# A change to a kernel

A Trainium2 kernel in Tile. Each change is traced through the code before it is run; then its result is given, and at the end why.

## The inputs

From the reference program:

~~~python
D_MODEL = 1024
BATCH = 1
SEQ = 512
DEPTH = 2
GRID_W = 64
CTX_LEN = 256
MIX_WIDTH = D_MODEL
RET_WIDTH = MIX_WIDTH // 2
POOL_WIDTH = MIX_WIDTH - RET_WIDTH
RET_HEADS = 4
RET_HEAD_DIM = RET_WIDTH // RET_HEADS
RET_CHUNK = 128
POOL_WINDOWS = (2, 4, 8, 16)
POOL_GROUPS = len(POOL_WINDOWS)
POOL_GROUP_DIM = POOL_WIDTH // POOL_GROUPS
IN_PROJ_WIDTH = 4 * RET_WIDTH + POOL_WIDTH
IN_PROJ_SPLITS = (RET_WIDTH, 2 * RET_WIDTH, 3 * RET_WIDTH, 4 * RET_WIDTH)
N_GROUPS = 4
EXPERTS_PER_GROUP = 8
N_EXPERTS = N_GROUPS * EXPERTS_PER_GROUP
TOP_K = 2
EXPERT_FF = D_MODEL // 2
MOE_BLOCK = 128
ROPE_BASE = 10000.0
NORM_EPS = 1e-6
kernel_name = "hybrid_retention_pool_hmoe_dit"
_drawn_inputs = setup_inputs
def setup_inputs(seed: int = 0) -> dict:
    key = jax.random.key(seed)
    ks = jax.random.split(key, 24)
    f32 = jnp.float32
    def nrm(k, shape, scale):
        return jax.random.normal(k, shape, f32) * scale
    gamma0 = 1.0 - 2.0 ** (-5.0 - np.arange(RET_HEADS, dtype=np.float32))
    logit0 = jnp.asarray(np.log(gamma0 / (1.0 - gamma0)), f32)
    return {
        "x": nrm(ks[0], (BATCH, SEQ, D_MODEL), 1.0),
        "c": nrm(ks[1], (BATCH, D_MODEL), 1.0),
        "ctx": nrm(ks[2], (BATCH, CTX_LEN, D_MODEL), 1.0),
        "c_ctx": nrm(ks[3], (D_MODEL,), 1.0),
        "ada_w": nrm(ks[4], (DEPTH, D_MODEL, 6 * D_MODEL), 0.5 * D_MODEL ** -0.5),
        "ada_b": nrm(ks[5], (DEPTH, 6 * D_MODEL), 0.02),
        "norm1_g": 1.0 + nrm(ks[6], (DEPTH, D_MODEL), 0.1),
        "w_in": nrm(ks[7], (DEPTH, D_MODEL, IN_PROJ_WIDTH), D_MODEL ** -0.5),
        "decay_fwd": logit0[None, :] + nrm(ks[8], (DEPTH, RET_HEADS), 0.05),
        "decay_bwd": logit0[None, :] + nrm(ks[9], (DEPTH, RET_HEADS), 0.05),
        "pool_w": nrm(ks[10], (DEPTH, POOL_GROUPS, POOL_GROUP_DIM, POOL_GROUP_DIM), POOL_GROUP_DIM ** -0.5),
        "pool_scale": 1.0 + nrm(ks[11], (DEPTH, POOL_WIDTH), 0.1),
        "w_out": nrm(ks[12], (DEPTH, MIX_WIDTH, D_MODEL), MIX_WIDTH ** -0.5),
        "norm2_g": 1.0 + nrm(ks[13], (DEPTH, D_MODEL), 0.1),
        "router_g_w": nrm(ks[14], (DEPTH, D_MODEL, N_GROUPS), D_MODEL ** -0.5),
        "router_g_b": nrm(ks[15], (DEPTH, N_GROUPS), 0.01),
        "router_e_w": nrm(ks[16], (DEPTH, D_MODEL, N_EXPERTS), D_MODEL ** -0.5),
        "router_e_b": nrm(ks[17], (DEPTH, N_EXPERTS), 0.01),
        "exp_w_gate": nrm(ks[18], (DEPTH, N_EXPERTS, D_MODEL, EXPERT_FF), D_MODEL ** -0.5),
        "exp_w_up": nrm(ks[19], (DEPTH, N_EXPERTS, D_MODEL, EXPERT_FF), D_MODEL ** -0.5),
        "exp_w_down": nrm(ks[20], (DEPTH, N_EXPERTS, EXPERT_FF, D_MODEL), EXPERT_FF ** -0.5),
        "final_norm_g": 1.0 + nrm(ks[21], (D_MODEL,), 0.1),
    }
def setup_inputs(seed=0):
    import zlib
    import numpy as np
    out = dict(_drawn_inputs(seed))
    spreads = {}
    factors = {'router_g_b': 32.017, 'router_e_b': 6.64}
    for name, (base, spread) in spreads.items():
        noise = np.random.default_rng([zlib.crc32(name.encode()), seed]).standard_normal(out[name].shape)
        drawn = base * np.exp(spread * noise) if base else spread * noise
        out[name] = __import__('jax').numpy.asarray(drawn.astype(out[name].dtype))
    for name, factor in factors.items():
        out[name] = (out[name] * factor).astype(out[name].dtype)
    return out
~~~

## The kernel

This version passes the check below. Parts that the changes do not touch are left out, as marked.

~~~python
import math
from contextlib import ExitStack
import concourse.bass as bass
import concourse.tile as tile
from concourse import mybir
from concourse._compat import with_exitstack
F32 = mybir.dt.float32
F16 = mybir.dt.float16
BF16 = mybir.dt.bfloat16
I32 = mybir.dt.int32
U32 = mybir.dt.uint32
AF = mybir.ActivationFunctionType
ALU = mybir.AluOpType
AX = mybir.AxisListType
ET = mybir.EngineType
D = 1024
NLAT = 512
NCTX = 256
DEPTH = 2
H = 4
KC = 8
NE = 32
FF = 512
CAP = 96
WS = 64.0
IWS = 1.0 / WS
VS = 1024.0
EPS = 1e-6
KSC = 128.0 ** -0.5
WINS = (2, 4, 8, 16)
# ... lines 31 to 36 stand in the diff
@with_exitstack
def kernel_body(ctx: ExitStack, tc: tile.TileContext, a: dict, out: bass.AP):
    nc = tc.nc
    pc = ctx.enter_context(tc.tile_pool(name="const", bufs=1))
    pg = ctx.enter_context(tc.tile_pool(name="g", bufs=NG))
    prw = ctx.enter_context(tc.tile_pool(name="r", bufs=NR))
    pw = ctx.enter_context(tc.tile_pool(name="w", bufs=10))
    ps_ = ctx.enter_context(tc.tile_pool(name="s", bufs=6))
    pp = ctx.enter_context(tc.tile_pool(name="p", bufs=8, space=bass.MemoryType.PSUM))
    pd = ctx.enter_context(tc.tile_pool(name="d", bufs=1, space=bass.MemoryType.DRAM))
    ctx.enter_context(tc.manual_schedule())
    def G(shape, dt, name):
        return pg.tile(shape, dt, name=name, tag="G")
    def R(shape, dt, name):
        return prw.tile(shape, dt, name=name, tag="R")
    def W(shape, dt, name="wt"):
        return pw.tile(shape, dt, name=name, tag="W")
    def S(shape, dt=F32, name="st"):
        return ps_.tile(shape, dt, name=name, tag="S")
    def P(shape, name="pt"):
        return pp.tile(shape, F32, name=name, tag="P")
    V, A, Q, T = nc.vector, nc.scalar, nc.gpsimd, nc.tensor
    modr = [pd.tile([4, 2, D], F32, name=f"modr{l}") for l in range(DEPTH)]
    xs = [pd.tile([6 * 128, D], F32, name=f"xs{l}") for l in range(DEPTH)]
    items = []
    def ada_item(l, s, c):
        if s == 0:
            return ("ada", l, s, c), a["ada0"][l, c], [128, 4, 512]
        return ("ada", l, s, c), a["ada_w"][l, :, 2048:4096].rearrange("(p c) f -> p c f", c=KC)[:, c, :], [128, 2048]
    def mod_item(l, sec, q):
        return ("mod", l, sec, q), a["ada_w"][l, :, sec * D:(sec + 1) * D].rearrange(
            "(p c) f -> p c f", c=KC)[:, 2 * q:2 * q + 2, :], [128, 2, D]
    def win_item(l, g, hf):
        return ("win", l, g, hf), a["w_in"][l, g, hf * 512:(hf + 1) * 512, :].rearrange(
            "(c p) f -> p c f", p=128), [128, 4, 512]
    def wout_item(l, n, hf):
        return ("wout", l, n, hf), a["w_out"][l, hf * 512:(hf + 1) * 512, n * 512:(n + 1) * 512].rearrange(
            "(c p) f -> p c f", p=128), [128, 4, 512]
    def exp_item(l, e, m, hf):
        if m < 2:
            src = a[("exp_w_gate", "exp_w_up")[m]][l, e, hf * 512:(hf + 1) * 512, :].rearrange(
                "(c p) f -> p c f", p=128)
            return ("exp", l, e, m, hf), src, [128, 4, 512]
        src = a["exp_w_down"][l, e, hf * 256:(hf + 1) * 256, :].rearrange("(c p) f -> p c f", p=128)
        return ("exp", l, e, m, hf), src, [128, 2, 1024]
    MATS = [4, 0, 1, 2, 3]
    pk = [ada_item(0, 1, c) for c in range(KC)] + [ada_item(1, 0, c) for c in range(KC)]
    mk = [mod_item(0, s, q) for s in (4, 5) for q in range(4)]
    ada_plan = [[[] for _ in range(20)]]
    for n in ADA_PE:
        ada_plan[0][n].append(pk.pop(0))
    for n in ADA_DVE:
        ada_plan[0][n].append(mk.pop(0))
    assert not pk and not mk
    mk = [(1, s, q) for s in range(2, 6) for q in range(4)]
    ada_plan.append([[mod_item(*mk[n - 4])] if n > 3 else [] for n in range(20)])
    for l in range(DEPTH):
        if l:
            items += [win_item(l, g, hf) for g in (4, 0) for hf in range(2)]
        else:
            for n in (0, 1, "w0", 2, 3, "w1", 4, 5, 6, 7):
                items.append(win_item(0, 4, int(n[1])) if isinstance(n, str) else ada_item(0, 0, n))
        for n in range(20):
            mi, sub = divmod(n, 4)
            if sub < 2 and l <= mi < 4:
                items.append(win_item(l, MATS[mi + 1], sub))
            if mi == 4 and sub >= 2:
                items.append(wout_item(l, 0, sub - 2))
            items += ada_plan[l][n]
        items += [wout_item(l, 1, 0), wout_item(l, 1, 1)]
        ex = [exp_item(l, e, m, hf) for e in range(NE) for m in range(3) for hf in range(2)]
        items += ex[:2]
        items += ex[2:]
    st = {"nl": 0, "ng": 0, "depth": 4}
    raws = {}
    def pump():
        while st["nl"] < len(items) and st["nl"] - st["ng"] < st["depth"]:
            key, src, shape = items[st["nl"]]
            t = R(shape, F32, "raw")
            nc.sync.dma_start(out=t, in_=src)
            raws[key] = t
            st["nl"] += 1
    def get(*key):
        assert items[st["ng"]][0] == key, (items[st["ng"]][0], key)
        if key not in raws:
            st["depth"] = max(st["depth"], 1)
            pump()
        t = raws.pop(key)
        st["ng"] += 1
        return t
    cf = pc.tile([128, a["cf"].shape[1]], F32, name="cf")
    cvt = pc.tile([128, 80], F32, name="cv")
# ... lines 129 to 131 left out
    sel = pc.tile([128, KC, 32], F32, name="sel")
# ... lines 133 to 138 left out
    for j in range(2):
        t = G([128, 2, D], F32, "x")
        nc.sync.dma_start(out=t, in_=x_src[j * 256:(j + 1) * 256, :].rearrange("(t p) d -> p t d", p=128))
        xt.append(t)
    nc.sync.dma_start(out=cf[:, 0:CF0], in_=a["cf"][:, 0:CF0])
    st["depth"] = 5
# ... lines 145 to 154 left out
    iot32 = cslice(32)
# ... lines 156 to 164 left out
    par = pc.tile([128, a["par"].shape[1]], F32, name="par")
# ... lines 166 to 170 left out
    ones_c = pc.tile([128, 1], F32, name="ones_c")
    V.memset(ones_c, 1.0 / 128.0)
    mhalf = pc.tile([128, 8], F32, name="mhalf")
    V.memset(mhalf, -0.5)
    ones32 = pc.tile([128, 32], F32, name="ones32")
    V.memset(ones32, 1.0)
    ones16 = pc.tile([128, 128], F16, name="ones16")
    V.memset(ones16, 1.0)
    tri16 = pc.tile([128, 128], F16, name="tri16")
    zero16 = pc.tile([1, 4 * CAP], F16, name="zero16")
    V.memset(zero16, 0.0)
    dpos = pc.tile([128, 128], F32, name="dpos")
    dneg = pc.tile([128, 128], F32, name="dneg")
    lg = pc.tile([128, 16], F32, name="lg")
    nlg = pc.tile([128, 16], F32, name="nlg")
    lg128 = pc.tile([128, 16], F32, name="lg128")
    cdec = pc.tile([128, 16], F32, name="cdec")
    kdec = pc.tile([128, 16], F32, name="kdec")
    def decay_tables():
        lgx = pc.tile([128, 4, 16], F32, name="lgx")
        u, z, z2, acc = (lgx[:, i, :] for i in range(4))
        V.tensor_scalar(u, dec, -1.0, None, op0=ALU.mult)
        V.tensor_tensor(u, u, dec, op=ALU.max)
        A.activation(u, u, AF.Exp, scale=-1.0)
        V.tensor_scalar(z, u, 2.0, None, op0=ALU.add)
        V.reciprocal(z, z)
        V.tensor_tensor(z, z, u, op=ALU.mult)
        V.tensor_tensor(z2, z, z, op=ALU.mult)
# ... lines 199 to 204 left out
        V.tensor_tensor(acc, acc, z, op=ALU.mult)
        V.tensor_scalar(lg, dec, 0.0, None, op0=ALU.min)
        V.scalar_tensor_tensor(lg, acc, -2.0, lg, op0=ALU.mult, op1=ALU.add)
        V.tensor_scalar(nlg, lg, -1.0, None, op0=ALU.mult)
        V.tensor_scalar(lg128, lg, 128.0, None, op0=ALU.mult)
# ... lines 210 to 213 left out
    abT = [pc.tile([128, 16, 2], F32, name=f"abT{l}") for l in range(DEPTH)]
    adaps = {}
    ada_late = []
    def ada_chunk(l, s, c):
        first, last = (c % 2 == 0, c % 2 == 1) if s == 0 else (c == 0, c == KC - 1)
        if first:
            adaps[l, s] = P([128, 512], "adap")
        pt = adaps[l, s]
        raw = get("ada", l, s, c)
        for j in range(4):
            if s == 0:
                lhs, rhs = sel[:, 4 * (c % 2) + j, :], raw[:, j, :]
            else:
                lhs, rhs = sel[:, c, :], raw[:, j * 512:(j + 1) * 512]
# ... lines 228 to 232 left out
        bt = W([128, 512], F32, "adab")
        if s == 0:
            V.tensor_copy(bt, pt)
            ada_late.append((l, c // 2, bt))
            return
        nc.sync.dma_start(out=bt, in_=a["adab1"])
        V.tensor_tensor(bt, pt, bt, op=ALU.add)
# ... lines 240 to 244 left out
    def mod_chunk(l, sec, q):
        nv = 2 if l == 0 or sec < 2 else 1
        raw = get("mod", l, sec, q)
        if q == 0:
            accs[l, sec] = R([128, nv, D], F32, "acc")
        if q == 2 and sec >= 2:
            bt = W([128, 512], F32, "adab")
            nc.sync.dma_start(out=bt[0:64 * nv], in_=a["adab"][l, sec - 2, 0:64 * nv])
            gt = None
            if sec == 4:
                gt = W([128, 512], F32, "adag")
                nc.sync.dma_start(out=gt[0:64 * nv], in_=a["gm"][l, 0:64 * nv])
            adabg[l, sec] = (bt, gt)
        acc = accs[l, sec]
        for i in range(2):
            for v in range(nv):
                w_ = sel[:, 2 * q + i, v:v + 1]
                if q == 0 and i == 0:
                    V.tensor_scalar(acc[:, v], raw[:, i], w_, None, op0=ALU.mult)
                else:
                    V.scalar_tensor_tensor(acc[:, v], raw[:, i], w_, acc[:, v], op0=ALU.mult, op1=ALU.add)
        pump()
        if q == 3:
            mod_done.append((l, sec, nv))
    mod_done = []
    def mod_sums(keep=0):
        while len(mod_done) > keep:
            l, sec, nv = mod_done.pop(0)
            acc = accs.pop((l, sec))
            if sec < 2:
                pt = P([128, KC, 2], "abp")
# ... lines 276 to 280 left out
                V.tensor_tensor(o, pt, adac[:, l, sec].unsqueeze(2).to_broadcast([128, KC, 2]), op=ALU.add)
                if sec:
                    V.scalar_tensor_tensor(o, o, 1.0, adac[:, l, 2].unsqueeze(2).to_broadcast([128, KC, 2]),
                                           op0=ALU.add, op1=ALU.mult)
                continue
            np_ = 64 * nv
            bt, gt = adabg.pop((l, sec))
            pt = P([128, 512], "adap")
            for j in range(2 * nv):
# ... lines 290 to 296 left out
            for j in range(2 * nv):
                nc.sync.dma_start(out=modr[l][sec - 2, j // 2, (j % 2) * 512:(j % 2 + 1) * 512].unsqueeze(0),
                                  in_=bt[32 * j:32 * j + 1, :])
    def ada_columns():
        while ada_late:
            l, q, bt = ada_late.pop(0)
            tp = P([128, 2, 2, 2], "abp")
# ... lines 304 to 307 left out
            for sec in range(2):
                V.tensor_tensor(o[:, sec], tp[:, sec], ad[:, sec, q].unsqueeze(2).to_broadcast([128, 2, 2]), op=ALU.add)
            V.scalar_tensor_tensor(o[:, 1], o[:, 1], 1.0, ad[:, 2, q].unsqueeze(2).to_broadcast([128, 2, 2]),
                                   op0=ALU.add, op1=ALU.mult)
    def mod_rows(l, sec, nv=2, tmp_=True):
        t = (R if tmp_ else G)([128, nv, D], F32, "modrow")
        nc.scalar.dma_start(out=t, in_=modr[l][sec, 0:nv].unsqueeze(0).to_broadcast([128, nv, D]))
        return t
    rwa = pc.tile([128, 2, KC, 36], F32, name="rwa")
    rba = pc.tile([128, 2, 36], F32, name="rba")
    def rms(xin, eng=None):
        sq = W([128, D], BF16, "sqj")
        ss = S([128, 1], F32, "ss")
        A.activation(sq, xin, AF.Square, accum_out=ss)
        (eng or V).tensor_scalar(ss, ss, 1.0 / D, EPS, op0=ALU.mult, op1=ALU.add)
        Q.tensor_tensor(ss, ss, mhalf[:, 0:1], op=ALU.pow)
        return ss
    def conv_half(t, hi, lo):
        A.activation(hi, t, AF.Copy, scale=WS)
        V.scalar_tensor_tensor(lo, t, WS, hi, op0=ALU.mult, op1=ALU.subtract)
    convs = {}
    def conv_w(kind, l, g, hf):
        if hf == 0:
            convs[kind, l, g] = (G([128, KC, 512], F16, "whi"), G([128, KC, 512], F16, "wlo"))
        hi, lo = convs[kind, l, g]
        t = get(kind, l, g, hf)
        conv_half(t, hi[:, 4 * hf:4 * hf + 4, :], lo[:, 4 * hf:4 * hf + 4, :])
# ... lines 335 to 339 left out
    def split(hi, lo, src, eng=None):
        A.activation(hi, src, AF.Copy)
        (eng or V).tensor_tensor(lo, src, hi, op=ALU.subtract)
    SEGS = ((0, 0, 4), (1, 4, 2))
    def x_transpose(xtiles, v, chunks, dst):
        nt = SEGS[v][2]
        pts = [P([128, 512], "xT") for _ in chunks]
# ... lines 347 to 352 left out
    def alloc_hT():
        return (G([128, KC, 512], F16, "hTh"), G([128, KC, 512], F16, "hTl"), G([128, 2, KC, 256], F16, "hTc"))
    mod_pend = []
    def mod_flush(keep=0):
        while len(mod_pend) > keep:
            lo, tmp, hi, eng = mod_pend.pop(0)
            eng.tensor_tensor(lo, tmp, hi, op=ALU.subtract)
    def modulate(l, hT, src, v, c, in_sbuf):
# ... lines 361 to 364 left out
        hi = hTh[:, c, :] if v == 0 else hTc[:, 0, c, :]
        lo = hTl[:, c, :] if v == 0 else hTc[:, 1, c, :]
# ... lines 367 to 370 left out
        else:
            tmp = W([128, 512], F32, "hmod")[:, :n]
            V.tensor_scalar(tmp, src, sc, sh, op0=ALU.mult, op1=ALU.add)
            A.activation(hi, src, AF.Identity, scale=sc, bias=sh)
        mod_pend.append((lo, tmp, hi, Q if c % 2 else V))
        mod_flush(2)
    def x_transpose_mod(l, xtiles, hT, v, chunks=range(KC)):
        nt = SEGS[v][2]
        gs_ = 4 if v == 0 else 2
        for c0 in chunks[::gs_]:
            pts = [P([128, 512], "xT") for _ in range(gs_)]
# ... lines 382 to 396 left out
        (eng or V).tensor_scalar(late[0], late[0], late[1], None, op0=ALU.mult)
    def proj_T(hT, wt, col, do_ctx=True, do_lat=True):
        hTh, hTl, hTc = hT
        hi, lo = wt
        sl = slice(col * 128, (col + 1) * 128)
        pl = pcx = None
        if do_lat:
            pl = P([128, 512], "pjl")
            for c in range(KC):
                mm3(pl, hi[:, c, sl], lo[:, c, sl], hTh[:, c, :], hTl[:, c, :], c == 0, c == KC - 1)
        if do_ctx:
            pcx = P([128, 512], "pjc")[:, 0:256]
            for c in range(KC):
                mm3(pcx, hi[:, c, sl], lo[:, c, sl], hTc[:, 0, c, :], hTc[:, 1, c, :], c == 0, c == KC - 1)
        return pl, pcx
    def pool_lat(hT, wt, pls, chunks, groups=range(4)):
        hi, lo = wt
# ... lines 414 to 417 left out
    def proj_v(hT, wt, vt):
        hTh, hTl, hTc = hT
        hi, lo = wt
        sl = slice(256, 384)
        for t0, nt in ((0, 4), (4, 2)):
# ... lines 423 to 457 left out
        V.tensor_tensor(dm, dm, ident, op=ALU.add)
# ... lines 459 to 463 left out
        for t0, nt in ((0, 4), (4, 2)):
# ... lines 465 to 476 left out
        for dst, k_, t in ((pA[:, 0], f, 4), (pA[:, 1], b, 5), (pA[:, 2], f, 5), (pA[:, 3], b, 4),
                           (pB[:, 0], f, 0), (pC[:, 0], b, 3), (pB[:, 1], f, 1), (pC[:, 1], b, 2),
                           (pB[:, 2], f, 2), (pC[:, 2], b, 1)):
            T.matmul(dst, lhsT=k_[:, t, :], rhs=vt[:, t, :], start=True, stop=True)
        V.tensor_copy(sg_[:, 0:2], pA[:, 0:2])
        add = [(pA[:, 2], pA[:, 3])] + [(pB[:, i], pC[:, i]) for i in range(3)]
        for k_, (af, ab) in enumerate(add):
# ... lines 484 to 491 left out
        for t0, nt in job["segs"]:
# ... lines 493 to 499 left out
        for d, t0, nt in ((0, 0, 4), (1, 0, 4), (0, 5, 1), (1, 4, 1)):
# ... lines 501 to 508 left out
        for (t0, nt), sw in zip(job["segs"], job["sw"]):
# ... lines 510 to 528 left out
    def ret_mean(job):
        job["rs"] = []
        pm = P([128, 512], "pm")
        for (t0, nt), sq in zip(job["segs"], job["sq"]):
# ... lines 533 to 535 left out
        nt = sum(n for _, n in job["segs"])
# ... lines 537 to 540 left out
    def ret_out(job):
        rs = job["rs"]
        for (t0, nt), og in zip(job["segs"], job["og"]):
# ... lines 544 to 548 left out
            hi, lo = mix_dst(job["mix"], job["h"], t0 * 128, n)
            split(hi, lo, og[:, :n], Q)
    def pool_front(l, g, pl, pcx):
        w = WINS[g]
        nt = 808 if pcx is not None else 528
        pb = G([128, 2, 808], F32, "pb")
# ... lines 555 to 563 left out
        for o, n, src, _ in streams:
# ... lines 565 to 568 left out
        k_ = 2
# ... lines 570 to 575 left out
        for o, n, _, t0 in streams:
# ... lines 577 to 584 left out
    def pool_mm(pf, mix, pwt):
        l, g, cur, streams = pf
        for o, n, _, t0 in streams:
# ... lines 588 to 591 left out
            hi, lo = mix_dst(mix, 4 + g, t0, n)
# ... lines 593 to 669 left out
    def out_and_route(l, mix, job, nt):
        mh, ml, mc = mix
        nv = 2 if nt > 4 else 1
        wts = [convs.pop(("wout", l, 0))]
        rt = Route(l, nt)
        h2 = []
# ... lines 676 to 680 left out
        def y_mm(i, n, chunks, last):
            hi, lo = wts[n]
# ... lines 683 to 706 left out
        def norm2(i, last):
# ... lines 708 to 713 left out
            for n in range(2):
# ... lines 715 to 724 left out
                hi, lo = ht[:, 0, i % 2, sl], ht[:, 1, i % 2, sl]
                A.activation(hi, hf_, AF.Copy)
                if last and n:
                    return lambda: V.tensor_tensor(lo, hf_, hi, op=ALU.subtract)
                Q.tensor_tensor(lo, hf_, hi, op=ALU.subtract)
# ... lines 730 to 733 left out
        def rt_tr(i, qs):
            for q in qs:
                pt = P([128, 4, 128], "h2p")
# ... lines 737 to 739 left out
                hb = W([128, 512], F32, "h2T")
                A.copy(hb, pt.rearrange("p m n -> p (m n)"))
                hb_t[i, q] = hb
        def rt_mm(i, wait=False):
            v = 0 if i < 4 else 1
            pr = P([128, 512], "prl")
# ... lines 746 to 752 left out
        def rt_logits(i):
            V.scalar_tensor_tensor(rt.L[:, i, 0:36], prs.pop(i)[:, 0:36], ssx[i], rba[:, 0 if i < 4 else 1, :],
# ... lines 755 to 757 left out
        def router_load():
            t = W([128, 128], F32, "rcol")
            for s_ in range(2):
                for v in range(nv):
                    o = (s_ * nv + v) * KC
                    nc.scalar.dma_start(out=t[o:o + KC, :], in_=modr[l][1 + s_, v].rearrange("(c p) -> c p", p=128))
            rcol.append(t)
        def router_cols():
            n = 2 * nv * KC
            pt = P([128, 512], "rcp")
            T.transpose(pt[:, 0:n], rcol[0][0:n, :], ident[0:n, 0:n])
            ab = W([128, 2, nv, KC], F32, "rab")
            V.tensor_copy(ab.rearrange("p s v c -> p (s v c)"), pt[:, 0:n])
            rcol[0] = ab
        def router_prep():
            ab = rcol[0]
            pb = P([128, 512], "rcb")
            for v in range(nv):
                V.tensor_tensor(rwa[:, v], rw[:, l], ab[:, 1, v].unsqueeze(2).to_broadcast([128, KC, 36]), op=ALU.mult)
                for c in range(KC):
                    T.matmul(pb[:, v * 36:(v + 1) * 36], lhsT=ab[:, 0, v, c:c + 1].to_broadcast([128, 128]),
                             rhs=rw[:, l, c, :], start=(c == 0), stop=(c == KC - 1))
                V.tensor_tensor(rba[:, v], pb[:, v * 36:(v + 1) * 36], rb[:, l, :], op=ALU.add)
        def load_rows(v):
            if v == 0:
                rows.append(R([128, nv, D], F32, "modrow"))
                nc.scalar.dma_start(out=rows[0], in_=modr[l][0, 0:nv].unsqueeze(0).to_broadcast([128, nv, D]))
            t = R([128, 2, D], F32, "modrow")
            (nc.sync if v else nc.scalar).dma_start(out=t, in_=modr[l][1:3, v].unsqueeze(0).to_broadcast([128, 2, D]))
            rows.append(t)
# ... lines 788 to 803 left out
        wts.append(convs.pop(("wout", l, 1)))
        ret_out(job)
        y_mm(0, 1, heads + pools, False)
        st["depth"] = NR - 2
        conv_e(l, 0, 0, 0)
        router_prep()
        for i in range(nt):
# ... lines 811 to 827 left out
            elif i:
                rt_mm(i - 1, lastt)
                if not lastt:
                    rt.choose(i - 1)
# ... lines 832 to 837 left out
            if i == 1:
                rt_mm(0)
                rt.choose(0)
            resid(i, 1, V)
            if lastt:
                rt_tr(i, (1,))
                rt_logits(i - 1)
                rt.choose(i - 1)
# ... lines 846 to 853 left out
        st["depth"] = NR
# ... lines 855 to 858 left out
        rt.positions(0, i)
        rt_logits(i)
        pe = W([128, nt, CAP], F16, "pe")
        rt.choose(i, [lambda j=j: make_sel(pe, rt.posm[:, :, 0:1], (j,), V) for j in range(i)])
        g0 = gather_first(h2, pe, nt, range(2))
        new_conv(l, 0, 2)
        low = norm2(i, True)
        rt.positions(i, nt)
        make_sel(pe, rt.posm[:, :, 0:1], (i,), V)
        low()
        g0 += gather_first(h2, pe, nt, range(2, 4))
        conv_lo(lows.pop())
        conv_lo(conv_hi(l, 0, 2, 1))
        return h2, rt, (pe, g0)
    class Route:
        def __init__(self, l, nt):
            self.nt = nt
            self.tmp = G([128, nt, 232], F32, "rtmp")
            self.L = self.tmp[:, :, 0:40]
            V.memset(self.L[:, :, 36:40], -1e30)
            self.ix = W([128, nt, 16], U32, "rix")
            self.oh = W([128, nt, 32], F16, "roh")
            self.v4 = pc.tile([128, nt, 32, 4], F16, name=f"rv{l}", tag="rv")
            self.posm = pc.tile([128, nt, 32], F32, name=f"rp{l}", tag="rp")
            self.ov = pc.tile([128, 6, 32], F32, name=f"ov{l}", tag="ov")
            self.novi = pc.tile([1, 1], I32, name=f"nov{l}")
        def choose(self, i, between=()):
# ... lines 886 to 906 left out
            V.tensor_scalar(o1, iot32, ef[:, 0:1], None, op0=ALU.is_equal)
            V.scalar_tensor_tensor(self.oh[:, i], iot32, ef[:, 1:2], o1, op0=ALU.is_equal, op1=ALU.add)
        def positions(self, i0, i1):
            nt, oh = i1 - i0, self.oh
            pos = P([128, 512], "pos")[:, 0:nt * 32].rearrange("p (t e) -> p t e", e=32)
# ... lines 912 to 915 left out
            V.scalar_tensor_tensor(self.posm[:, i0:i1], pos, 1.0, oh[:, i0:i1], op0=ALU.add, op1=ALU.mult)
        def values(self):
            nt, tmp, oh, v4 = self.nt, self.tmp, self.oh, self.v4
            g0, o1, o2, tv = tmp[:, :, 56:60], tmp[:, :, 120:152], tmp[:, :, 152:184], tmp[:, :, 184:216]
            gs, w1, w2, ex = (tmp[:, :, 220 + i] for i in range(4))
            def bc(x, n=32):
                return x.unsqueeze(2).to_broadcast([128, nt, n])
            V.tensor_tensor(g0, self.L[:, :, 32:36], bc(tmp[:, :, 40], 4), op=ALU.subtract)
            V.tensor_tensor(ex, tmp[:, :, 49], tmp[:, :, 48], op=ALU.subtract)
            A.activation(g0, g0, AF.Exp)
            A.activation(ex, ex, AF.Exp)
            V.tensor_tensor(o2, oh, o1, op=ALU.subtract)
            V.tensor_tensor(v4[:, :, :, 0], oh, bc(tokv[:, 0:nt]), op=ALU.mult)
            V.tensor_reduce(gs, g0, axis=AX.X, op=ALU.add)
            V.tensor_scalar(w1, ex, 1.0, None, op0=ALU.add)
            V.reciprocal(gs, gs)
            V.reciprocal(w1, w1)
            V.tensor_tensor(w1, w1, gs, op=ALU.mult)
            V.tensor_tensor(w2, w1, ex, op=ALU.mult)
            V.tensor_tensor(o1, o1, bc(w1), op=ALU.mult)
            V.tensor_tensor(o2, o2, bc(w2), op=ALU.mult)
            V.tensor_tensor(tv, o1, o2, op=ALU.add)
            V.tensor_scalar(tv, tv, VS, None, op0=ALU.mult)
            for q in range(1, 4):
                V.tensor_copy(v4[:, :, :, q], tv)
                if q < 3:
                    V.tensor_tensor(tv, tv, v4[:, :, :, q], op=ALU.subtract)
        def overflow(self):
            nt = self.nt
            cnt = P([128, 512], "cnt")[:, 0:32]
            for j in range(nt):
                T.matmul(cnt, lhsT=ones16, rhs=self.oh[:, j, :], start=(j == 0), stop=(j == nt - 1))
            ov = self.ov
            nb, cu, cv_ = ov[:, 0], ov[:, 1], ov[:, 2]
            V.tensor_copy(cv_, cnt)
            V.tensor_scalar(nb, cv_, float(CAP), None, op0=ALU.is_gt)
            m = 2
            while m * CAP < nt * 128:
                V.scalar_tensor_tensor(nb, cv_, float(m * CAP), nb, op0=ALU.is_gt, op1=ALU.add)
                m += 1
            src, dst = nb, cu
            for k_ in (1, 2, 4, 8, 16):
                V.tensor_copy(dst[:, 0:k_], src[:, 0:k_])
                V.tensor_tensor(dst[:, k_:], src[:, k_:], src[:, 0:32 - k_], op=ALU.add)
                src, dst = dst, (cv_ if dst is cu else cu)
            self.nb, self.cum = nb, src
            V.tensor_copy(self.novi, src[0:1, 31:32])
    def make_sel(dst, posb, tiles, eng=None):
        for i in tiles:
            (eng or Q).tensor_scalar(dst[:, i, :], iot1, posb[:, i, :], None, op0=ALU.is_equal)
    def gather_mm(h2, pe, nt, tiles, pts):
        for k, pt in pts:
            q, r = divmod(k, 2)
            for m in range(4):
                c = 4 * q + m
                for i in tiles:
                    T.matmul(pt[:, m, :], lhsT=h2[i // 2][:, r, i % 2, c * 128:(c + 1) * 128],
                             rhs=pe[:, i, :], start=False, stop=(i == nt - 1 and m == 3))
    def gather_first(h2, pe, nt, ks):
        pts = [(k, P([128, 4, CAP], "pgx")) for k in ks]
        for _, pt in pts:
            T.matmul(pt.rearrange("p m n -> p (m n)"), lhsT=zero16[0:1, 0:128], rhs=zero16[0:1, 0:4 * CAP],
                     start=True, stop=False)
        gather_mm(h2, pe, nt, range(nt - 1), pts)
        return pts
    def gather_last(h2, pe, nt, pts):
        gather_mm(h2, pe, nt, (nt - 1,), pts)
        xh = W([128, KC, CAP], F16, "xh")
        xl = W([128, KC, CAP], F16, "xl")
# ... lines 985 to 987 left out
    def gather(h2, pe, nt):
        xh = W([128, KC, CAP], F16, "xh")
        xl = W([128, KC, CAP], F16, "xl")
        for q in range(2):
            for r, dst in ((0, xh), (1, xl)):
                pt = P([128, 4, CAP], "pgx")
                for m in range(4):
                    c = 4 * q + m
                    for i in range(nt):
                        T.matmul(pt[:, m, :], lhsT=h2[i // 2][:, r, i % 2, c * 128:(c + 1) * 128],
                                 rhs=pe[:, i, :], start=(i == 0), stop=(i == nt - 1))
                if r == 0:
                    A.copy(dst[:, 4 * q:4 * q + 4, :], pt)
                else:
                    V.tensor_copy(dst[:, 4 * q:4 * q + 4, :], pt)
        return xh, xl
    def slot_vals(pe, v4e, nt):
        pv = P([128, 512], "psv")
        for i in range(nt):
            T.matmul(pv[0:CAP, 0:4], lhsT=pe[:, i, :], rhs=v4e(i), start=(i == 0), stop=(i == nt - 1))
        sv = S([128, 8], F32, "sv")
        si = S([128, 1], I32, "si")
        V.tensor_copy(sv[0:CAP, 0:1], pv[0:CAP, 0:1])
        V.tensor_reduce(sv[0:CAP, 1:2], pv[0:CAP, 1:4], axis=AX.X, op=ALU.add)
        V.tensor_scalar(sv[0:CAP, 1:2], sv[0:CAP, 1:2], IWS / VS, None, op0=ALU.mult)
        V.tensor_scalar(sv[0:CAP, 2:3], sv[0:CAP, 0:1], 0.5, 8192.0, op0=ALU.is_lt, op1=ALU.mult)
        V.scalar_tensor_tensor(si[0:CAP], sv[0:CAP, 0:1], -1.0, sv[0:CAP, 2:3], op0=ALU.add, op1=ALU.add)
        if nt > 4:
            V.tensor_scalar(sv[0:CAP, 4:5], sv[0:CAP, 0:1], NLAT + 0.5, None, op0=ALU.is_lt)
            V.tensor_scalar(sv[0:CAP, 5:6], sv[0:CAP, 0:1], NLAT + 0.5, None, op0=ALU.is_gt)
        return sv, si
    def gate_up(w, xe, out_ps):
        hi, lo = w
        xh, xl = xe
        for f in range(4):
            sl = slice(f * 128, (f + 1) * 128)
            for c in range(KC):
                mm3(out_ps[:, f, :], hi[:, c, sl], lo[:, c, sl], xh[:, c, :], xl[:, c, :], c == 0, c == KC - 1)
    def act_gate(pg_):
        sg = W([128, 4, CAP], F32, "sg")
        A.activation(sg, pg_, AF.Silu, scale=IWS)
        return sg
    def act_up(pu, sg):
        V.scalar_tensor_tensor(sg, pu, IWS, sg, op0=ALU.mult, op1=ALU.mult)
        at = W([128, 2, 4, CAP], F16, "at")
        A.copy(at[:, 0], sg)
        V.tensor_tensor(at[:, 1], sg, at[:, 0], op=ALU.subtract)
        return at
    def down(w, at, sv, yt):
        hi, lo = w
        for n in range(2):
            pt = P([128, 512], "pdn")
            for f in range(4):
                mm3(pt[0:CAP, :], at[:, 0, f, :], at[:, 1, f, :], hi[:, f, n * 512:(n + 1) * 512],
                    lo[:, f, n * 512:(n + 1) * 512], f == 0, f == 3)
            A.activation(yt[0:CAP, n * 512:(n + 1) * 512], pt[0:CAP, :], AF.Copy, scale=sv[0:CAP, 1:2])
    def gate_rows(yg, sv, g2r, nv):
        if nv == 1:
            return [g2r[0:CAP, 0, n * 512:(n + 1) * 512] for n in range(2)]
        gs = []
        for n in range(2):
            sl = slice(n * 512, (n + 1) * 512)
            gn = yg[0:CAP, 1, sl]
            gc = W([128, 512], F32, "gc")[0:CAP, :]
            Q.tensor_tensor(gn, g2r[0:CAP, 0, sl], sv[0:CAP, 4:5].to_broadcast([CAP, 512]), op=ALU.mult)
            Q.tensor_tensor(gc, g2r[0:CAP, 1, sl], sv[0:CAP, 5:6].to_broadcast([CAP, 512]), op=ALU.mult)
            Q.tensor_tensor(gn, gn, gc, op=ALU.add)
            gs.append(gn)
        return gs
    def scatter(l, yg, si, gs, eng):
        yt = yg[:, 0, :]
        for n in range(2):
            yn = yt[0:CAP, n * 512:(n + 1) * 512]
            eng.tensor_tensor(yn, yn, gs[n], op=ALU.mult)
        Q.indirect_dma_start(
            out=xs[l], out_offset=bass.IndirectOffsetOnAxis(ap=si[0:CAP, :1], axis=0),
            in_=yt[0:CAP, :], in_offset=None, bounds_check=6 * 128 - 1, oob_is_err=False,
            compute_op=ALU.add)
    def new_conv(l, e, m):
        shp = [128, KC, 512] if m < 2 else [128, 4, 1024]
        convs[l, e, m] = (G(shp, F16, "whi"), G(shp, F16, "wlo"))
    def conv_e(l, e, m, hf):
        if hf == 0:
            new_conv(l, e, m)
        hi, lo = convs[l, e, m]
        t = get("exp", l, e, m, hf)
        k_ = 4 if m < 2 else 2
        conv_half(t, hi[:, k_ * hf:k_ * hf + k_, :], lo[:, k_ * hf:k_ * hf + k_, :])
        pump()
    def conv_hi(l, e, m, hf):
        k_ = 4 if m < 2 else 2
        sl = slice(k_ * hf, k_ * hf + k_)
        hi, lo = convs[l, e, m]
        t = get("exp", l, e, m, hf)
        A.activation(hi[:, sl, :], t, AF.Copy, scale=WS)
        return lo[:, sl, :], t, hi[:, sl, :]
    def conv_lo(low):
        lo, t, hi = low
        V.scalar_tensor_tensor(lo, t, WS, hi, op0=ALU.mult, op1=ALU.subtract)
        pump()
    def moe(l, h2, rt, pe0, nt, post_load=None):
        nv = 2 if nt > 4 else 1
        posm, v4 = rt.posm, rt.v4
        pes = {}
        def prep(e):
            pe = W([128, nt, CAP], F16, "pe")
            make_sel(pe, posm[:, :, e:e + 1], range(nt))
            pes[e] = pe
        def front_x(e):
            return gather(h2, pes[e], nt)
# ... lines 1098 to 1103 stand in the diff
        rt.values()
        g2r = mod_rows(l, 3, nv, False)
        sv = None
# ... lines 1107 to 1114 stand in the diff
            if sv is not None:
                gs = gate_rows(yg, sv, g2r, nv)
            pgt = P([128, 4, CAP], "pgate")
            gate_up(convs.pop((l, e, 0)), xe, pgt)
            sg = act_gate(pgt)
            if nx:
                conv_e(l, e + 1, 0, 0)
                if not early:
                    conv_e(l, e + 1, 0, 1)
            put = P([128, 4, CAP], "pup")
            gate_up(convs.pop((l, e, 1)), xe, put)
            at = act_up(put, sg)
            if sv is None:
                sv, si = front_v(e)
                rt.overflow()
                gs = gate_rows(yg, sv, g2r, nv)
            if nx:
                conv_e(l, e + 1, *((0, 1) if early else (1, 0)))
                xe = front_x(e + 1)
                if early:
                    conv_e(l, e + 1, 1, 0)
                conv_e(l, e + 1, 1, 1)
            elif l == 0:
                st["depth"] = 4
                conv_w("win", 1, 4, 0)
                conv_w("win", 1, 4, 1)
            else:
# ... lines 1142 to 1211 stand in the diff
    dtabs = decay_tables()
    next(dtabs)
    norm_in_place(xt)
    V.tensor_scalar(iot1, iot[:, 0:CAP], 1.0, None, op0=ALU.add)
    V.tensor_scalar(tri16, dtab, 0.0, None, op0=ALU.is_gt)
    V.tensor_scalar(dpos, dtab, 0.0, None, op0=ALU.max)
    V.tensor_scalar(dneg, dtab, -1.0, 0.0, op0=ALU.mult, op1=ALU.max)
    xT = [G([128, 4, 512], F32, "xTl") for _ in range(2)]
    x_transpose(xt, 0, range(4), xT)
    hT = alloc_hT()
    def quarter(q):
        for c in (2 * q, 2 * q + 1):
            ada_chunk(0, 0, c)
    def columns(q):
        ada_columns()
        for c in (2 * q, 2 * q + 1):
            modulate(0, hT, xT[c // 4][:, c % 4, :], 0, c, True)
    next(dtabs, None)
    quarter(0)
    wt = convs["win", 0, 4] = (G([128, KC, 512], F16, "whi"), G([128, KC, 512], F16, "wlo"))
    raw = get("win", 0, 4, 0)
    A.activation(wt[0][:, 0:2, :], raw[:, 0:2, :], AF.Copy, scale=WS)
    columns(0)
    V.scalar_tensor_tensor(wt[1][:, 0:2, :], raw[:, 0:2, :], WS, wt[0][:, 0:2, :], op0=ALU.mult, op1=ALU.subtract)
    mod_flush()
    conv_half(raw[:, 2:4, :], wt[0][:, 2:4, :], wt[1][:, 2:4, :])
    pump()
    pls = [P([128, 512], "pjl") for _ in range(4)]
    xc = G([128, 2, D], F32, "x")
    nc.sync.dma_start(out=xc, in_=c_src.rearrange("(t p) d -> p t d", p=128))
    xTc = G([128, KC, 256], F32, "xTc")
    for q in range(1, 4):
        pool_lat(hT, wt, pls, (2 * q - 2,))
        if q < 3:
            x_transpose(xt, 0, (2 * q + 2, 2 * q + 3), xT)
        else:
            x_transpose([xc], 1, range(2), [xTc])
            x_transpose([xc], 1, range(2, 4), [xTc])
        quarter(q)
        if q == 3:
            x_transpose([xc], 1, range(4, 6), [xTc])
        if q == 2:
            st["depth"] = 5
        pool_lat(hT, wt, pls, (2 * q - 1,), (0, 1))
        columns(q)
        mod_flush()
# ... lines 1258 to 1271 left out
    st["depth"] = 4
    mix, job = mixer(0, hT, True, pls)
    h2, rt, pe0 = out_and_route(0, mix, job, 6)
    moe(0, h2, rt, pe0, 6)
    xt = []
    for j in range(3):
        t = G([128, 2, D], F32, "x")
# ... lines 1279 to 1281 left out
        xt.append(t)
# ... lines 1283 to 1286 left out
    pls = [P([128, 512], "pjl") for _ in range(4)]
    for hf in range(2):
        conv_w("win", 1, 0, hf)
# ... lines 1290 to 1293 left out
    st["depth"] = 4
    mix, job = mixer(1, hT, False, pls)
    h2, rt, pe0 = out_and_route(1, mix, job, 4)
    fg = []
    def load_fg():
        fg.append(G([128, D], F32, "fg"))
        nc.scalar.dma_start(out=fg[0], in_=a["fng"].unsqueeze(0).to_broadcast([128, D]))
    moe(1, h2, rt, pe0, 4, load_fg)
    xf = []
    for i in range(4):
        xx = G([128, D], F32, "xf")
        (nc.scalar if i % 2 else nc.sync).dma_start(out=xx, in_=xs[1][i * 128:(i + 1) * 128, :])
        xf.append(xx)
    for i, xx in enumerate(xf):
        ss = rms(xx)
        V.scalar_tensor_tensor(xx, xx, ss, fg[0], op0=ALU.mult, op1=ALU.mult)
        nc.sync.dma_start(out=out[0, i * 128:(i + 1) * 128, :], in_=xx)
def _constants(np):
# ... lines 1312 to 1331 left out
    iot32 = np.broadcast_to(np.arange(32, dtype=f)[None], (128, 32))
    iotg = np.floor(iot32 / 8).astype(f)
# ... lines 1334 to 1338 left out
    pcol = np.stack([127 - p, p], axis=1).astype(f)
    dt = (np.arange(128)[None, :] - p[:, None]).astype(f)
    return np.concatenate([ident, edge, iot, iot32, iotg, tokv, colsel, pcol, dt, cos, sin], axis=1).astype(f)
def _arrays(inputs):
# ... lines 1343 to 1345 left out
    o = {n: g[n] for n in ("x", "ctx", "ada_w", "pool_w", "w_out", "exp_w_gate", "exp_w_up", "exp_w_down")}
# ... lines 1347 to 1349 left out
    adac = np.concatenate([b0, gn], axis=1).transpose(3, 0, 1, 2).reshape(128, 48)
    cs = np.stack([g["c"].reshape(128, KC), g["c_ctx"].reshape(128, KC)], axis=2).reshape(128, 16)
    dec = np.stack([g["decay_fwd"], g["decay_bwd"]], axis=1).reshape(1, 16)
    o["cvec"] = np.ascontiguousarray(np.concatenate([cs, adac, np.broadcast_to(dec, (128, 16))], axis=1))
    w = g["w_in"].reshape(DEPTH, D, 5, 4, 128)
    heads = w[:, :, 0:4].transpose(0, 3, 1, 2, 4).reshape(DEPTH, 4, D, 512)
    pool = w[:, :, 4].reshape(DEPTH, 1, D, 512)
    o["w_in"] = np.ascontiguousarray(np.concatenate([heads, pool], axis=1))
# ... lines 1358 to 1365 left out
    rw = np.concatenate([g["router_e_w"], g["router_g_w"]], axis=2)
    rw = rw.reshape(DEPTH, KC, 128, 36).transpose(2, 0, 1, 3).reshape(128, -1)
    rb = np.concatenate([g["router_e_b"], g["router_g_b"]], axis=1).reshape(1, 72)
    psc = g["pool_scale"].reshape(DEPTH, 4, 128).transpose(2, 0, 1).reshape(128, 8)
    o["par"] = np.ascontiguousarray(np.concatenate(
        [rw, np.broadcast_to(rb, (128, 72)), psc], axis=1))
    o["fng"] = g["final_norm_g"]
    return o
def kernel(**inputs):
# ... lines 1375 to 1382 left out
    o = nc.dram_tensor("out_0_dram", (1, NLAT, D), F32, kind="ExternalOutput").ap()
# ... lines 1384 to 1387 left out
~~~

## The check

Each version is built for the chip and then run in the instruction-level simulator with its race detector on. The run must end, and the outputs must be finite and agree with the reference within bounds. A version can fail by a data race, a semaphore race, a deadlock, NaN or inf, wrong values, a read of memory that it has not written, or a refusal by the build. The simulator fills memory that was never written with NaN and refuses most reads of bytes that still belong to an earlier tile. Tile gives a tile its slot at its first write; tiles of one tag take their slots in the order in which the code first writes them, while other ready work may be reordered; a deadlock over slots is found when the kernel is built. The race detector takes semaphore waits and drains, with what follows from them, as order. Queue order serves between TensorE's matmuls and transposes, except in the row-tile case below; on another engine it does not order a compute instruction's write after an earlier compute instruction's read, whatever the distance. It also counts as data races, when nothing orders them, two engines on one PSUM bank and 32-partition quadrant, reads included; two matmuls from different row tiles of one tiling mode into one bank and quadrant; and two Pool instructions in which different Q7 cores both read or both write the same 16 partitions, the cores being counted from each operand's start partition. A wait on an engine's compute instruction covers its earlier compute instructions. Most reads of SBUF or PSUM bytes last written under another tensor's name are refused, padding included.

## Change 1, to the kernel above

~~~diff
--- before.py
+++ after.py
@@ -31,6 +31,7 @@
 NG = 14
 NR = 7
 EARLY_UP = (28, 30)
+OVF = 8
 CF0 = 522
 ADA_PE = [0, 1, 2, 3, 4, 4, 6, 6, 8, 8, 10, 12, 12, 14, 16, 18]
 ADA_DVE = [5, 7, 9, 11, 13, 15, 17, 18]
@@ -1098,6 +1099,67 @@
         def front_v(e):
             pe = pes.pop(e)
             return slot_vals(pe, lambda i: v4[:, i, e, :], nt)
+        def overflow_blocks():
+            _, vals = nc.values_load_multi_w_load_instructions(
+                rt.novi[0:1, 0:1], engines=mybir.ALL_ENGINES, min_val=0, max_val=16)
+            nov = vals[0]
+            bc = pc.tile([128, 6], F32, name=f"bc{l}")
+            eix = pc.tile([1, 1], I32, name=f"eix{l}")
+            V.memset(bc[:, 0:1], -1.0)
+            with tc.If(nov > 0):
+                with tc.For_i(0, nov) as _i:
+                    V.tensor_scalar(bc[:, 0:1], bc[:, 0:1], 1.0, None, op0=ALU.add)
+                    cmp, eq = rt.ov[:, 3], rt.ov[:, 4]
+                    V.tensor_scalar(cmp, rt.cum, bc[:, 0:1], None, op0=ALU.is_le)
+                    V.tensor_reduce(bc[:, 1:2], cmp, axis=AX.X, op=ALU.add)
+                    V.tensor_tensor(cmp, cmp, rt.nb, op=ALU.mult)
+                    V.tensor_reduce(bc[:, 2:3], cmp, axis=AX.X, op=ALU.add)
+                    V.tensor_tensor(bc[:, 3:4], bc[:, 0:1], bc[:, 2:3], op=ALU.subtract)
+                    V.tensor_scalar(bc[:, 3:4], bc[:, 3:4], 1.0, float(CAP), op0=ALU.add, op1=ALU.mult)
+                    V.tensor_scalar(eq, iot32, bc[:, 1:2], None, op0=ALU.is_equal)
+                    V.tensor_copy(eix, bc[0:1, 1:2])
+                    _, ev = nc.values_load_multi_w_load_instructions(
+                        eix[0:1, 0:1], engines=[ET.SP], min_val=0, max_val=NE - 1)
+                    ev = ev[0]
+                    eqb = eq.unsqueeze(1).to_broadcast([128, nt, 32])
+                    pm = W([128, nt, 32], F32, "pm2")
+                    V.tensor_tensor(pm, posm, eqb, op=ALU.mult)
+                    pb = W([128, nt, 1], F32, "pb2")
+                    V.tensor_reduce(pb[:, :, 0], pm, axis=AX.X, op=ALU.add)
+                    V.tensor_scalar(pb[:, :, 0], pb[:, :, 0], bc[:, 3:4], None, op0=ALU.subtract)
+                    vb = W([128, nt, 4], F16, "vb2")
+                    for q in range(4):
+                        V.tensor_tensor(pm, v4[:, :, :, q], eqb, op=ALU.mult)
+                        vf = W([128, nt], F32, "vf2")
+                        V.tensor_reduce(vf, pm, axis=AX.X, op=ALU.add)
+                        V.tensor_copy(vb[:, :, q], vf)
+                    pe = W([128, nt, CAP], F16, "pe")
+                    make_sel(pe, pb, range(nt))
+                    xe = gather(h2, pe, nt)
+                    sv, si = slot_vals(pe, lambda i: vb[:, i, :], nt)
+                    ws = []
+                    rawb = R([128, 2048], F32, "raw")
+                    for m in range(3):
+                        shp = [128, KC, 512] if m < 2 else [128, 4, 1024]
+                        hi, lo = G(shp, F16, "whi"), G(shp, F16, "wlo")
+                        nm = ("exp_w_gate", "exp_w_up", "exp_w_down")[m]
+                        rr, k_ = (512, 4) if m < 2 else (256, 2)
+                        for hf in range(2):
+                            raw = rawb.rearrange("p (c n) -> p c n", c=k_)
+                            nc.sync.dma_start(out=raw, in_=a[nm][l, bass.ds(ev, 1), hf * rr:(hf + 1) * rr, :].rearrange(
+                                "a (c p) f -> p (a c) f", p=128))
+                            conv_half(raw, hi[:, k_ * hf:k_ * hf + k_, :], lo[:, k_ * hf:k_ * hf + k_, :])
+                        ws.append((hi, lo))
+                    pgt = P([128, 4, CAP], "pgate")
+                    gate_up(ws[0], xe, pgt)
+                    sg = act_gate(pgt)
+                    put = P([128, 4, CAP], "pup")
+                    gate_up(ws[1], xe, put)
+                    at = act_up(put, sg)
+                    yg = G([128, 2, D], F32, "ye")
+                    gs = gate_rows(yg, sv, g2r, nv)
+                    down(ws[2], at, sv, yg[:, 0, :])
+                    scatter(l, yg, si, gs, V)
         st["depth"] = NR
         pes[0], g0 = pe0
         xe = gather_last(h2, pes[0], nt, g0)
@@ -1107,8 +1169,6 @@
         for e in range(NE):
             nx = e + 1 < NE
             early = e >= EARLY_UP[l]
-            if e == NE - 2:
-                st["depth"] = NR - 1
             if nx:
                 prep(e + 1)
             yg = G([128, 2, D], F32, "ye")
@@ -1142,70 +1202,15 @@
                 post_load()
             down(convs.pop((l, e, 2)), at, sv, yg[:, 0, :])
             scatter(l, yg, si, gs, Q if nx else V)
+            if e == OVF - 2:
+                st["depth"] = NR - 1
+            if e == OVF:
+                overflow_blocks()
+                st["depth"] = NR
             if nx:
                 sv, si = front_v(e + 1)
                 conv_e(l, e + 1, 2, 0)
                 conv_e(l, e + 1, 2, 1)
-        _, vals = nc.values_load_multi_w_load_instructions(
-            rt.novi[0:1, 0:1], engines=mybir.ALL_ENGINES, min_val=0, max_val=16)
-        nov = vals[0]
-        bc = pc.tile([128, 6], F32, name=f"bc{l}")
-        eix = pc.tile([1, 1], I32, name=f"eix{l}")
-        V.memset(bc[:, 0:1], -1.0)
-        with tc.If(nov > 0):
-            with tc.For_i(0, nov) as _i:
-                V.tensor_scalar(bc[:, 0:1], bc[:, 0:1], 1.0, None, op0=ALU.add)
-                cmp, eq = rt.ov[:, 3], rt.ov[:, 4]
-                V.tensor_scalar(cmp, rt.cum, bc[:, 0:1], None, op0=ALU.is_le)
-                V.tensor_reduce(bc[:, 1:2], cmp, axis=AX.X, op=ALU.add)
-                V.tensor_tensor(cmp, cmp, rt.nb, op=ALU.mult)
-                V.tensor_reduce(bc[:, 2:3], cmp, axis=AX.X, op=ALU.add)
-                V.tensor_tensor(bc[:, 3:4], bc[:, 0:1], bc[:, 2:3], op=ALU.subtract)
-                V.tensor_scalar(bc[:, 3:4], bc[:, 3:4], 1.0, float(CAP), op0=ALU.add, op1=ALU.mult)
-                V.tensor_scalar(eq, iot32, bc[:, 1:2], None, op0=ALU.is_equal)
-                V.tensor_copy(eix, bc[0:1, 1:2])
-                _, ev = nc.values_load_multi_w_load_instructions(
-                    eix[0:1, 0:1], engines=[ET.SP], min_val=0, max_val=NE - 1)
-                ev = ev[0]
-                eqb = eq.unsqueeze(1).to_broadcast([128, nt, 32])
-                pm = W([128, nt, 32], F32, "pm2")
-                V.tensor_tensor(pm, posm, eqb, op=ALU.mult)
-                pb = W([128, nt, 1], F32, "pb2")
-                V.tensor_reduce(pb[:, :, 0], pm, axis=AX.X, op=ALU.add)
-                V.tensor_scalar(pb[:, :, 0], pb[:, :, 0], bc[:, 3:4], None, op0=ALU.subtract)
-                vb = W([128, nt, 4], F16, "vb2")
-                for q in range(4):
-                    V.tensor_tensor(pm, v4[:, :, :, q], eqb, op=ALU.mult)
-                    vf = W([128, nt], F32, "vf2")
-                    V.tensor_reduce(vf, pm, axis=AX.X, op=ALU.add)
-                    V.tensor_copy(vb[:, :, q], vf)
-                pe = W([128, nt, CAP], F16, "pe")
-                make_sel(pe, pb, range(nt))
-                xe = gather(h2, pe, nt)
-                sv, si = slot_vals(pe, lambda i: vb[:, i, :], nt)
-                ws = []
-                rawb = R([128, 2048], F32, "raw")
-                for m in range(3):
-                    shp = [128, KC, 512] if m < 2 else [128, 4, 1024]
-                    hi, lo = G(shp, F16, "whi"), G(shp, F16, "wlo")
-                    nm = ("exp_w_gate", "exp_w_up", "exp_w_down")[m]
-                    rr, k_ = (512, 4) if m < 2 else (256, 2)
-                    for hf in range(2):
-                        raw = rawb.rearrange("p (c n) -> p c n", c=k_)
-                        nc.sync.dma_start(out=raw, in_=a[nm][l, bass.ds(ev, 1), hf * rr:(hf + 1) * rr, :].rearrange(
-                            "a (c p) f -> p (a c) f", p=128))
-                        conv_half(raw, hi[:, k_ * hf:k_ * hf + k_, :], lo[:, k_ * hf:k_ * hf + k_, :])
-                    ws.append((hi, lo))
-                pgt = P([128, 4, CAP], "pgate")
-                gate_up(ws[0], xe, pgt)
-                sg = act_gate(pgt)
-                put = P([128, 4, CAP], "pup")
-                gate_up(ws[1], xe, put)
-                at = act_up(put, sg)
-                yg = G([128, 2, D], F32, "ye")
-                gs = gate_rows(yg, sv, g2r, nv)
-                down(ws[2], at, sv, yg[:, 0, :])
-                scatter(l, yg, si, gs, V)
     iot1 = pc.tile([128, CAP], F16, name="iot1")
     st["depth"] = NR
     pump()
~~~

### Trace

1. The diff, hunk by hunk.
- Hunk 1 adds the constant `OVF = 8`.
- Hunk 2 wraps the overflow code unchanged in `overflow_blocks()`. It touches `rt.novi`, `rt.ov`, `bc`, `eix`, DRAM `xs[l]`, and tags W (10 slots), R (7), G (14), P (8) and S (6).
- Hunk 3 removes `st["depth"] = NR - 1` at `e == NE - 2`. This affects tag R prefetch.
- Hunk 4 sets depth 6 after the scatter of e = 6 and calls `overflow_blocks()` after the scatter of e = 8. It then restores depth 7 and deletes the block after the loop.

2. Are the block's inputs written before the new position? `rt.overflow()` runs under `if sv is None`, on trip e = 0, and writes `nb`, `cum` and `novi`. `rt.values()` (for `v4`) and `g2r = mod_rows(...)` precede the loop, and `posm` comes from `out_and_route`. `cmp`, `eq`, `bc[:, 0:4]` and `eix` are each written in the block before they are read. Every input has an earlier writer.

3. Does scoping change a value? `sv, si, xe, pe, yg, gs, at` are now locals of the nested function. The outer `xe` for expert 9 and `pes[9]` survive, and `front_v(9)` pops `pes[9]` afterwards. `pes[e]` in `prep` is a dict entry that the block never assigns. No name is clobbered.

4. Tag R at the call. `pump` loads while `nl - ng < depth`, and each `conv_e` does one `get` followed by `pump()`.
- Up to the scatter of e = 6, depth is 7 and 7 raws are outstanding.
- At `conv_e(l,7,2,0)`, the get leaves 6 and `6 < 6` is false, so nothing loads. At `(7,2,1)` the get leaves 5 and one load restores 6.
- Trips 7 and 8 hold the count at 6. At the call, the six prefetched raws are (9,2,0), (9,2,1), (10,0,*) and (10,1,*), all with readers after the block.
- `rawb` is the seventh tile, so 6 + 1 = 7 = `NR`.
- Among the other R tiles, `rows` and `accs` belong to `out_and_route` and the mixer, and `g2r` uses `tmp_=False`, which is tag G. The passing depth of 7 in this loop already needs all 7 slots for raws.

The count fits exactly. After the block, `conv_e(l,9,2,0)` leaves 5 and loads two, and those slots come from `rawb` and the raw just converted.

5. Removal at `e == NE - 2`. No `rawb` follows the loop any more.
- Layer 0: depth stays 7 until `st["depth"] = 4` at e = 31, and the extra prefetched item is a layer 1 `win` raw. Seven outstanding raws is the steady state, and `conv_w("win",1,4,*)` takes two of them without loading more.
- Layer 1: `items` runs out.

Neither layer asks for an eighth slot.

6. Tag G, tiles that live across the block. `G` tiles are up to 8 KiB per partition, with 14 slots.
- `h2`: indexed `h2[i // 2]`, giving 3 tiles for nt = 6 and 2 for nt = 4. It is taken as tag G from its shape [128,2,2,1024] F16; the allocating lines are left out.
- `g2r`: 1 tile.
- Expert 9 weights: `early` is false at e = 8 (28, 30), so `conv_e(l,9,0,0..1)` and `conv_e(l,9,1,0..1)` have both run. That is two hi/lo pairs, 4 tiles, read by `gate_up` on trip 9 after the block.
- `rt.tmp` is last read in `values()`. Trip 8's `yg` and down pair have all their readers before the block.

The total is 8 for layer 0 and 7 for layer 1.

7. Tag G inside the block. It allocates three pairs plus `yg`, which is 7 tiles. For layer 0, 8 + 7 = 15 > 14, so the question is whether all seven must be live at once.
- First writes come in code order: gate hi, lo, up hi, lo, down hi, lo, then `yg`. The six weights take the six free slots.
- `yg` is first written in `gate_rows` (`Q.tensor_tensor(gn, ...)`, nv = 2). That line follows `gate_up(ws[0], xe, pgt)`, the last reader of the gate pair.
- Those matmuls depend on `xe`, the conversions and a P slot, and none of these depends on `yg`.
- The gate pair is therefore released and `yg` takes one of its slots. The peak is 8 + 6 = 14 = `NG`, with no spare.

For layer 1 the peak is 7 + 7 = 14 even without reuse.

8. Comparison with the old position. In layer 0, the tiles across the block were `h2` (3), `g2r` (1) and the `win` pair (2), so 6 + 7 = 13. The passing code did not need in-block reuse on G, and the new position does. In-block reuse does occur on tag W: `pm, pb, vb, 4 vf, pe, xh, xl, sg, at, 2 gc` make 14 tiles on 10 slots in the passing version. G reuse inside this loop body is the same mechanism. The lines that might allocate a further long-lived G tile in `out_and_route` (residual tiles) are left out. The residual reaches the next layer through `xs[l]`, which is reloaded after `moe`.

9. Tag W. Three tiles cross the block: `pes[9]`, and `xh`, `xl` of expert 9. `rt.oh` ends at `overflow()`. That leaves 7 slots.
- `pm, pb, vb` hold 3. The four `vf` tiles fill up to 7, and each is released after its `tensor_copy`.
- `pm` frees after q = 3, and `pe` takes a slot. `pb` frees after `make_sel`.
- With `xh, xl` the live set is `vb, pe, xh, xl`, which is 4. `slot_vals` then frees `vb` and `pe`.
- `sg` and `at` bring it to 4 at most, and the two `gc` tiles are short-lived.

The peak stays at or under 7, and no release waits on a later first write.

10. Tags P and S. Trip 8's `pgt`, `put`, gather tiles and `pdn` are all read before the call, so no PSUM tile crosses the block. The outer `sv, si` of expert 8 end at its scatter, and the block adds 2 of the 6 S slots.

11. Accumulating DMAs into `xs[l]`. The Trainium skill page "DMA: Bandwidth & Descriptors" states that an accumulating DMA beside another access of the same bytes can lose a write unless the earlier DMA's semaphore is awaited. The order is now scatter 8, the overflow scatters, then scatter 9. All of them name the whole pool tile in `out=xs[l]`, where `xs` comes from `pd.tile`, so Tile tracks the write-after-write, and the `If` block is scheduled as a discrete unit. In-bounds indices within one scatter stay unique per expert block. The moved additions change only fp32 rounding order.

12. Prefetch DMAs in flight across the block. The six raw loads on `nc.sync` are issued before it and first read after it. Their slots were released by conversions that also precede the block. The block's own loads target `rawb` only, so no bytes are shared.

13. Weighing. No certain fault was found. The possible faults, in rank order:
- a G slot deadlock at build in layer 0, where the count is exactly 14 of 14;
- the exact fit on R, at 7 of 7;
- ordering across the block boundary.

The riskiest new access is the first write of the block's `yg`, and it is closed by `gate_up(ws[0], xe, pgt)` releasing the gate pair beforehand. The forecast is a pass, with deadlock over slots as the main alternative.

Verdict before the run: it passes the check (chance of passing: 66 in 100).

### Result

The version deadlocked.

~~~text
DeadlockException: Deadlock detected!
Tile pm2_7322 (needed by I-7290, BassTileConditionalBlock from kernel.py::1109) is waiting for a slot of tag 'W' of pool 'w' (bufs=10); only 3 of that tag's slots are held (by pe_6898, xh_7130, xl_7131), but this control-flow block can't start until as many are free as its body uses.
If the tiles on a line above must be live at the same time, raise bufs= for their tag or give some of them another tag.
  line 1389, in kernel: with tile.TileContext(nc) as tc:
~~~

## Trying a fix

The message names tag W, 10 slots: `pe`, `xh` and `xl` hold 3, leaving 7, and the conditional block starts only when its body's need is free. In layer 0 the body creates 14 W tiles, so it likely needs more than 7. Moving the call inside the loop set this off: `prep(e + 1)` and `front_x(e + 1)` on trip 8 have made expert 9's tiles, which are read after the block. Tag G has the same slip: `h2` likely 3, `g2r` 1 and two weight pairs 4 leave 6 of 14, while the body names 7 tiles. A repair must free both tags before the block. Postponing expert 9's selection, gather and up pair does so at the chosen position; raising `bufs` would cost SBUF for both tags.

~~~diff
--- before.py
+++ after.py
@@ -1170,5 +1170,5 @@
             nx = e + 1 < NE
             early = e >= EARLY_UP[l]
-            if nx:
+            if nx and e != OVF:
                 prep(e + 1)
             yg = G([128, 2, D], F32, "ye")
@@ -1189,5 +1189,7 @@
                 rt.overflow()
                 gs = gate_rows(yg, sv, g2r, nv)
-            if nx:
+            if e == OVF:
+                pass
+            elif nx:
                 conv_e(l, e + 1, *((0, 1) if early else (1, 0)))
                 xe = front_x(e + 1)
@@ -1208,4 +1210,8 @@
                 overflow_blocks()
                 st["depth"] = NR
+                prep(e + 1)
+                conv_e(l, e + 1, 1, 0)
+                xe = front_x(e + 1)
+                conv_e(l, e + 1, 1, 1)
             if nx:
                 sv, si = front_v(e + 1)
~~~

At the block no W tile is held, so all 10 slots are free as in the old position. On G, layer 0 holds 3 + 1 + 2 = 6, plus 7 makes 13 of 14. The raws keep their order: 6 outstanding plus `rawb` fill the 7 R slots exactly. Expert 9's selection, gather and up pair are written before `front_v` and trip 9 read them. The exact R count and prefetched loads crossing the block remain the risks; a pass is likely. Chance of passing: 83 in 100.

The patched version passed the check.

The run confirms that the deadlock is gone at the intended position; the patched version was not run on a chip. The patch cures the fault. It gives up issuing expert 9's selection, gather and up conversion before the block. "Tag G has the same slip" and "must free both tags" are not shown: the message names W alone, and `h2` being in tag G rests on left-out lines. Whether postponing only `prep` and `front_x` would have sufficed is not shown.

## Why change 1 failed

The rule that decides the case is stated in the message: a control-flow block starts only when as many slots of a tag are free as its body uses. In this kernel, where `tc.manual_schedule()` keeps the written order on every engine, slots held by prefetched tiles whose readers come after the block cannot be freed by waiting. In the kernel before the change the block followed the expert loop, and the last trip (`nx` false) prefetched no selection or gather tiles.

On a chip. The build stops while the instructions are being ordered, so no program exists and nothing reaches a chip.

The trace in hindsight. Step 9 went wrong. It counted the three crossing tiles and the 7 free slots correctly. It then closed with "The peak stays at or under 7, and no release waits on a later first write." This assumed that a `tc.If` body takes slots one tile at a time, up to its live peak.

Step 8 supplied that assumption: "In-block reuse does occur on tag W". It had counted 14 tiles, but at a position where no prefetched W tile crossed the block. That showed reuse only with the pool free. Step 11 called the block "a discrete unit" without applying this to slots. Setting 14 body tiles against 7 free slots would have shown the risk.

Step 7 rests on the same reuse. It sets 7 G tiles against 6 free slots in layer 0. The message names only tag W, and the patched version postpones expert 9's up pair together with the W tiles, so whether G would also block is not settled here. Step 13 ranked G and R and left W out.

To carry over. When a control-flow block such as `tc.If` is moved to a place that prefetched tiles are live across, compare, for each pool tag, the slots left free by tiles written before the block and read in it or after it with the number of tiles the body allocates (up to `bufs`) as the cautious bound, not with the body's live peak.
